# Hymba-style block: window pooling, RG-LRU branch, output projection, gated feed-forward

A Trainium2 kernel in raw Bass, and a series of changes to it. Each change is traced through the code, then its result is given.

The kernel normalises the input rows and projects them in column blocks. It runs a windowed-mean branch and a gated linear recurrence on the projections, then an output projection and a gated feed-forward. Matrix products run on pe, the large ones with operands split into `F32R` high and low parts; act copies the high parts and evaluates activations, dve and pool subtract to get low parts and do elementwise work, and the sync queue moves most of the data. Buffers sit at fixed offsets in one SBUF arena, many sharing bytes at different times, and PSUM is eight named banks. Nothing is scheduled automatically: each engine has its own instruction stream, and order between streams comes only from `then_inc` increments matched by `wait_ge` counts. The small tile `sp` carries the decay parameters: dve writes the absolute value of lambda to `sp[:, 0]`, act writes the exponential of its negative to `sp[:, 1]`, and `softplus` on dve turns that into the scales `sp[:, 6]` and `sp[:, 7]`.

## The inputs

The reference program's inputs, by name, type and shape:

~~~text
x: float32 [1, 1024, 1024]
ln1_g: float32 [1, 1024]
w_in: float32 [1, 1024, 1536]
pool_w: float32 [1, 4, 128, 128]
pool_scale: float32 [1, 512]
conv_w: float32 [1, 4, 512]
conv_b: float32 [1, 512]
w_a: float32 [1, 8, 64, 64]
b_a: float32 [1, 512]
w_i: float32 [1, 8, 64, 64]
b_i: float32 [1, 512]
lam: float32 [1, 512]
gn_pool_g: float32 [1, 512]
gn_lru_g: float32 [1, 512]
w_out: float32 [1, 1024, 1024]
ln2_g: float32 [1, 1024]
w_ffn_gate: float32 [1, 1024, 2816]
w_ffn_up: float32 [1, 1024, 2816]
w_ffn_down: float32 [1, 2816, 1024]
lnf_g: float32 [1024]
~~~

## The kernel

This version passes the check below. Parts that the changes do not touch are left out, as marked.

~~~python
from contextlib import ExitStack
import concourse.bass as bass
from concourse import mybir
F32 = mybir.dt.float32
F32R = mybir.dt.float32r
ALU = mybir.AluOpType
ACT = mybir.ActivationFunctionType
P = 128
KIB = 1024
def hymba_pool_rglru_block(nc, x, ln1_g, w_in, pool_w, pool_scale, conv_w, conv_b, w_a, b_a, w_i, b_i,
                           lam, gn_pool_g, gn_lru_g, w_out, ln2_g, w_gate, w_up, w_down, lnf_g, out):
    S, D = x.shape[1], x.shape[2]
    HALF = S // 2
    TT = S // P
    KT = D // P
    GW = pool_w.shape[1] * pool_w.shape[2]
    GT = GW // P
    TAPS = conv_w.shape[1]
    HD = w_a.shape[2]
    F = w_gate.shape[2]
    FT = F // P
    NP = FT // 2
    KH = KT // 2
    PAD = 16
    WINDOWS = (2, 4, 8, 16)
    EPS = 1e-6
    LRU_C = 8.0
    COLS = list(range(GT, 2 * GT)) + list(range(GT)) + list(range(2 * GT, 3 * GT))
    NC_IN = len(COLS)
    POOL0, GATE0 = GT, 2 * GT
    xf = x.rearrange("b s d -> (b s) d")
    outf = out.rearrange("b s d -> (b s) d")
    w_in_v = w_in[0].rearrange("(k p) n -> p k n", p=P)
    w_out_v = w_out[0].rearrange("(k p) n -> p k n", p=P)
    w_gate_v = w_gate[0].rearrange("(k p) n -> p k n", p=P)
    w_up_v = w_up[0].rearrange("(k p) n -> p k n", p=P)
    hid_ops = nc.dram_tensor("hid_ops", [NP, 7, P, HALF], F32, kind="Internal")
    with ExitStack() as ctx:
        BASE = (nc.sbuf_base + 255) // 256 * 256
        ctx.enter_context(nc.sbuf_tensor("arena", [P, 207 * 256], F32))
        def at(name, kib, shape, dt=F32):
            return nc.alloc_sbuf_tensor_at(name, shape, dt, offset=BASE + int(kib * KIB))
        h = at("h", 0, [P, TT, D])
        nT_hi = at("nT_hi", 32, [P, KT, S], F32R)
        nT_lo = at("nT_lo", 64, [P, KT, S], F32R)
        w_raw = at("w_raw", 96, [P, 2, KT, P])
        w_hi = [at(f"w_hi{s}", 104 + 4 * s, [P, KT, P], F32R) for s in range(2)]
        w_lo = [at(f"w_lo{s}", 112 + 4 * s, [P, KT, P], F32R) for s in range(2)]
        xc = [at(f"xc{s}", 120 + 4 * s, [P, S]) for s in range(2)]
        sumA = at("sumA", 128, [P, PAD + S])
        sumB = at("sumB", 132.125, [P, PAD + S])
        rg = at("rg", 136.25, [P, S])
        ig = at("ig", 140.25, [P, S])
        ag = at("ag", 144.25, [P, S])
        t2b = at("t2b", 148.25, [P, S])
        y = [at(f"y{g}", 152.25 + 16 * g, [P, GT, S]) for g in range(2)]
        gate_w = [at(f"gate_w{g}", 184.25 + 2 * g, [P, GT, P]) for g in range(2)]
        pool_ws = at("pool_ws", 188.25, [P, GT, P])
        ub = [at(f"ub{s}", 190.25 + 4.125 * s, [P, PAD + S]) for s in range(2)]
        wo_hi = [at(f"wo_hi{s}", 120 + 16 * s, [P, GT, 512], F32R) for s in range(2)]
        wo_lo = [at(f"wo_lo{s}", 128 + 16 * s, [P, GT, 512], F32R) for s in range(2)]
        xs2 = [at(f"xs2_{s}", 108 + 8 * s, [P, D]) for s in range(2)]
        raw = [at(f"raw{b}", (120, 152.25)[b], [P, KH, S]) for b in range(2)]
        T_lo = [at(f"T_lo{b}", (120, 152.25)[b], [P, KH, S], F32R) for b in range(2)]
        T_hi = [at(f"T_hi{b}", (136, 168.25)[b], [P, KH, S], F32R) for b in range(2)]
        gu_raw = [at(f"gu_raw{s}", 96 + 8 * s, [P, 2, KT, P]) for s in range(2)]
        RING = 4
        RING_AT = (184.25, 188.25, 192.25, 112)
        r_hi = [at(f"r_hi{s}", RING_AT[s], [P, KH, P], F32R) for s in range(RING)]
        r_lo = [at(f"r_lo{s}", RING_AT[s] + 2, [P, KH, P], F32R) for s in range(RING)]
        x_hi, x_lo = at("x_hi", 168.25, [P, KH, P], F32R), at("x_lo", 172.25, [P, KH, P], F32R)
        wsum = {name: at(f"wsum_{name}", 196.25 + 2 * j, [P, KH, P]) for j, name in enumerate(("S1", "S2", "S4"))}
        def blk(j):
            return 34 + 4 * j if j < 4 else 66 + 4 * (j - 4)
        m1 = at("m1", blk(0), [P, HALF])
        u2 = at("u2", blk(1), [P, HALF])
        u3 = at("u3", blk(2), [P, HALF])
        hid = [[at("hid00", 116, [P, HALF]), at("hid01", 118, [P, HALF])],
               [at("hid10", blk(3), [P, HALF]), at("hid11", blk(4), [P, HALF])]]
        hsum = {name: at(f"hsum_{name}", blk(5 + j), [P, HALF]) for j, name in enumerate(("S1", "S2", "S4"))}
        def part(base, first, tokens):
            return [base + 4 * (first + k) + 2 * tokens for k in range(KH)]
        FREE_RAW0 = [96 + 2 * j for j in range(4)]
        FREE_B11 = part(32, 0, 0) + part(64, 0, 0)
        FREE_T2 = part(168.25, 0, 1) + part(152.25, 0, 1)
        FREE_B21 = part(32, KH, 0) + part(64, KH, 0)
        FREE_T3 = part(136, 0, 1) + part(120, 0, 1)
        FREE_T1 = part(136, 0, 0) + part(120, 0, 0)
        FREE_T4 = part(168.25, 0, 0) + part(152.25, 0, 0)
        FREE_B22 = part(32, KH, 1) + part(64, KH, 1)
        FREE_END = [104, 106, 108, 110, 112, 114, 184.25, 186.25, 188.25]
        EARLY, STEPS = 4, 5
        RING_H = (FREE_RAW0 + FREE_END[0:1], FREE_B11[0:4] + FREE_END[1:2], FREE_B11[4:8] + FREE_END[2:3],
                  FREE_T2[0:4] + FREE_END[3:4], FREE_T2[4:8] + FREE_END[4:5])
        h_raw = [at(f"h_raw{s}", RING_H[0][s], [P, HALF]) for s in range(STEPS)]
        h_hi = [at(f"h_hi{s}", RING_H[1][s], [P, HALF], F32R) for s in range(STEPS)]
        h_lo = [at(f"h_lo{s}", RING_H[2][s], [P, HALF], F32R) for s in range(STEPS)]
        d_hi = [at(f"d_hi{s}", RING_H[3][s], [P, 512], F32R) for s in range(STEPS)]
        d_lo = [at(f"d_lo{s}", RING_H[4][s], [P, 512], F32R) for s in range(STEPS)]
        DN_AT = FREE_B21 + FREE_T3 + FREE_T1 + FREE_T4 + FREE_B22 + FREE_END[5:]
        DN_ORDER = [("11", k) for k in range(NP)] + [(b, k) for k in range(NP) for b in ("22", "12")] \
            + [("21", k) for k in range(NP)]
        dn = {bk: at(f"dn{bk[0]}_{bk[1]}", DN_AT[j], [P, 512]) for j, bk in enumerate(DN_ORDER)}
        fin_sq = at("fin_sq", 192.25, [P, D])
        g_row = at("g_row", 198.5, [P, D])
        rb = at("rb", 198.5, [P, HALF])
        diag = at("diag", 152.25, [P, HALF])
        ones_sq = at("ones_sq", 206.5, [P, P])
        ident = at("ident", 202.5, [P, P])
        vec = at("vec", 203, [P, 64])
        invp = at("invp", 203.25, [P, PAD])
        ones = at("ones", 203.375, [P, 8])
        ssq = at("ssq", 203.5, [P, 3 * TT])
        ssq_a = at("ssq_a", 203.625, [P, TT])
        var = at("var", 203.75, [P, 3 * TT])
        var_a = at("var_a", 203.875, [P, TT])
        sd = at("sd", 204, [P, 3 * TT])
        rstd = at("rstd", 204.25, [P, 3 * TT])
        tmp = at("tmp", 204.5, [P, 3 * TT])
        gvar = at("gvar", 204.75, [P, 2 * TT])
        gsd = at("gsd", 205, [P, 2 * TT])
        grstd = at("grstd", 205.25, [P, 2 * TT])
        sp = at("sp", 205.5, [P, 8, GT])
        dfix = at("dfix", 205.75, [P, PAD])
        early = at("early", 205.875, [P, 8])
        vrows = at("vrows", 206, [P, P])
        psum = [ctx.enter_context(nc.psum_tensor(f"bank{b}", [P, 512], F32)) for b in range(8)]
        pj, pg, pt = psum[0:4], psum[4:6], psum[6:8]
        def sem(name):
            return ctx.enter_context(nc.semaphore(name))
        x_in = [sem(f"x_in{t}") for t in range(TT)]
        rows_in, grow_in, small_in = sem("rows_in"), sem("grow_in"), sem("small_in")
        w_in_slot = [sem(f"w_in_slot{s}") for s in range(2)]
        wo_in = sem("wo_in")
        gu_in = [sem(f"gu_in{s}") for s in range(2)]
        hid_out = sem("hid_out")
        h_raw_in = [sem(f"h_raw_in{s}") for s in range(STEPS)]
        dn_in = {bk: sem(f"dn_in{bk[0]}_{bk[1]}") for bk in DN_ORDER}
        stored = sem("stored")
        consts = sem("consts")
        zeroed = sem("zeroed")
        w_lo_ok = sem("w_lo_ok")
        ix_ok = sem("ix_ok")
        ssum_ok = sem("ssum_ok")
        nlo_a_ok = sem("nlo_a_ok")
        r_lo_ok = sem("r_lo_ok")
        sq_ok = sem("sq_ok")
        sd_ok = sem("sd_ok")
        n_hi_ok = sem("n_hi_ok")
        w_hi_ok = sem("w_hi_ok")
        exp_ok = sem("exp_ok")
        vec_ok = sem("vec_ok")
        u_ok = sem("u_ok")
        u_first_ok = sem("u_first_ok")
        rb_ok = sem("rb_ok")
        gate_evac = sem("gate_evac")
        t2_ok = sem("t2_ok")
        sqrt_ok = sem("sqrt_ok")
        sq_a_ok = sem("sq_a_ok")
        fin_act_ok = sem("fin_act_ok")
        psq_ok = sem("psq_ok")
        lsq_ok = sem("lsq_ok")
        ys_hi_ok, wo_hi_ok = sem("ys_hi_ok"), sem("wo_hi_ok")
        raw_ok = sem("raw_ok")
        t_hi_ok = sem("t_hi_ok")
        r_hi_ok = sem("r_hi_ok")
        m1_ok = sem("m1_ok")
        silu1_ok, silu2_ok = sem("silu1_ok"), sem("silu2_ok")
        h_hi_ok, d_hi_ok = sem("h_hi_ok"), sem("d_hi_ok")
        a_ok = sem("a_ok")
        dve_step = sem("dve_step")
        abs_ok, decay_ok = sem("abs_ok"), sem("decay_ok")
        diag_ok = sem("diag_ok")
        var_ok = sem("var_ok")
        xs_ok = sem("xs_ok")
        n_lo_ok = sem("n_lo_ok")
        xc_ok = sem("xc_ok")
        clamp_ok = sem("clamp_ok")
        scan_ok = sem("scan_ok")
        d_ok = sem("d_ok")
        pool_y = sem("pool_y")
        lmul_ok = sem("lmul_ok")
        lru_y = sem("lru_y")
        ys_lo_ok, wo_lo_ok = sem("ys_lo_ok"), sem("wo_lo_ok")
        op_evac = sem("op_evac")
        nlo_b_ok = sem("nlo_b_ok")
        t_ok = sem("t_ok")
        t_lo_ok = sem("t_lo_ok")
        wsum_ok = sem("wsum_ok")
        u2_ok, u3_ok, c22_ok, c21_ok, c12_ok = (sem(n) for n in ("u2_ok", "u3_ok", "c22_ok", "c21_ok", "c12_ok"))
        hid1_ok, hid2_ok = sem("hid1_ok"), sem("hid2_ok")
        hsum_ok = sem("hsum_ok")
        h_lo_ok, d_lo_ok = sem("h_lo_ok"), sem("d_lo_ok")
        keep_ok = sem("keep_ok")
        var_a_ok = sem("var_a_ok")
        fin_g_ok = sem("fin_g_ok")
        dsum_ok = sem("dsum_ok")
        d_evac = sem("d_evac")
        fin_rstd_ok = sem("fin_rstd_ok")
        fin_ok = sem("fin_ok")
# ... lines 201 to 211 left out
        tail_ok = sem("tail_ok")
        VEC, row = {}, 0
        for name, rows in (("conv_w", TAPS * GT), ("conv_b", GT), ("b_a", GT), ("b_i", GT), ("lam", GT),
                           ("pool_scale", GT), ("gn_pool", GT), ("gn_lru", GT)):
            VEC[name] = row
            row += rows
        NROWS = row
        def v(name, j):
            return vec[:, VEC[name] + j:VEC[name] + j + 1]
        def f32(ap):
            return ap.bitcast(F32)
        def cols(c):
            return slice(c * P, (c + 1) * P)
        def half(i):
            return slice(i * HALF, (i + 1) * HALF)
        def padded(i):
            return slice(PAD + i * HALF, PAD + (i + 1) * HALF)
# ... lines 229 to 234 left out
        PRODUCTS = ("M1", "M6", "M2", "M7", "M5", "M4", "M3")
        A_OF = {"M1": "A11", "M6": "S2", "M2": "A12", "M7": "S3", "M5": "S1", "M4": "A22", "M3": "S4"}
        CHAIN = {"M1": 0, "M2": 0, "M6": 1, "M7": 1, "M4": 1, "M5": 2, "M3": 2}
        OPENS = ("M1", "M6", "M5")
        SECOND = ("M1", "M2", "M6", "M7", "M5", "M4", "M3")
        def products(f):
            return SECOND if f == 1 else PRODUCTS
        def entry(f, pr):
            return 4 + 7 * (f - 1) + products(f).index(pr)
        NE = 4 + 7 * (FT - 1)
        ENTRIES = [(0, a) for a in ("A11", "A12", "A21", "A22")] \
            + [(f, A_OF[pr]) for f in range(1, FT) for pr in products(f)]
        T_HI = [("T3", 0), ("T2", 0), ("T1", 0), ("T3", 1), ("T2", 1), ("T1", 1), ("T4", 0), ("T4", 1)]
        def done(n):
            return n + 2 if n < 4 else 1 if n == 4 else n + 1
        def slot(n):
            return n if n < 4 else (n - 5) % RING
        def hi_of(n):
            return x_hi if n == 4 else r_hi[slot(n)]
        def lo_of(n):
            return x_lo if n == 4 else r_lo[slot(n)]
        def before(n):
            return n - 5 if n < 9 else n - 4
        WSUMS = ("S1", "S3", "S2", "S4")
        def wsum_count(f, name):
            return 4 * (f - 1) + WSUMS.index(name) + 1
# ... lines 261 to 266 left out
        def chain_bank(f, c):
            return psum[(4 if f == 1 else 3 * (f % 2)) + c]
        NSTEP = 7 * NP
        DSUM_AT = {}
# ... lines 271 to 273 left out
        DSUMS = [nk for s in sorted(DSUM_AT) for nk in DSUM_AT[s]]
        DSUM_OF = {"M6": "T2", "M7": "T3", "M5": "T1", "M4": "T4"}
        def dsum_count(name, k):
            return DSUMS.index((name, k)) + 1
        D_BLOCK = {"M1": "11", "M6": "11", "M2": "21", "M7": "12", "M5": "12", "M4": "11", "M3": "22"}
        H_STORE = ("A11", "S2", "A12", "S3", "S1", "A22", "S4")
        D_QUAD = {"M6": (0, 1), "M2": (0, 0), "M7": (1, 1), "M5": (1, 1), "M4": (1, 0), "M3": (0, 1)}
        TAIL_K = range(NP - 4, NP)
        ADD_AT = {NP * (PRODUCTS.index(pr) + 1) + STEPS - 1 + m: (pr, m)
                  for pr in ("M6", "M2", "M7", "M5", "M4") for m in range(4)}
        KEEP_QUADS = ((0, 1), (1, 1), (1, 0))
        KEEP_AT = {NP + STEPS - 1: 1, NP + STEPS: 1, NP + STEPS + 1: 1, NP + STEPS + 2: 2, NP + STEPS + 3: 2,
                   NP + STEPS + 4: 2, NP + STEPS + 5: 2, NP + STEPS + 6: 1}
        FIN_ORDER = [4, 5, 6, 7, 0, 1, 2, 3]
        def quad(m, th, dh):
            return h[:, 4 * th + m, 512 * dh:512 * dh + 512]
        BATCHES = ((4, 6), (6, TT), (0, 4))
        NB = len(BATCHES)
        FIRST_PT = ((6, 7), (0, 1), (2, 3), (4, 5))
        def pt_of(n):
            return [psum[b] for b in (FIRST_PT[n] if n < 4 else (6, 7))]
        def sq_pos(n):
            return (n + 4) % TT if n < TT else n
        UNITS = [(0, 0), (1, 0), (0, 1), (1, 1)] + [(c, i) for c in range(2, NC_IN) for i in range(2)]
        def position(c, i):
            return UNITS.index((c, i))
        U_BY_ACT = [(c, i) for c, i in UNITS if i == 1 or not POOL0 <= c < GATE0]
        def u_count(c):
            return U_BY_ACT.index((c, 1)) + 1
        def after(c):
            return max(position(c, 0), position(c, 1)) + 1
        NCONST = 3 + 4 + PAD
        block = ctx.enter_context(nc.Block())
        @block.sync
        def _(sp_q):
            def load_w_in(c):
                if c >= 2:
                    sp_q.wait_ge(w_hi_ok, c - 1)
                    sp_q.wait_ge(w_lo_ok, c - 1)
                sp_q.dma_start(w_raw[:, c % 2], w_in_v[:, :, cols(COLS[c])]).then_inc(w_in_slot[c % 2], 16)
            def load_x(t):
                sp_q.dma_start(h[:, t, :], xf[cols(t), :]).then_inc(x_in[t], 16)
# ... lines 316 to 325 left out
            for name, src in (("conv_w", conv_w[0].rearrange("t (j p) -> (t j) p", p=P)),
                              ("conv_b", conv_b.rearrange("o (j p) -> (o j) p", p=P)),
                              ("b_a", b_a.rearrange("o (j p) -> (o j) p", p=P)),
                              ("b_i", b_i.rearrange("o (j p) -> (o j) p", p=P)),
                              ("lam", lam.rearrange("o (j p) -> (o j) p", p=P)),
                              ("pool_scale", pool_scale.rearrange("o (j p) -> (o j) p", p=P)),
                              ("gn_pool", gn_pool_g.rearrange("o (j p) -> (o j) p", p=P)),
                              ("gn_lru", gn_lru_g.rearrange("o (j p) -> (o j) p", p=P))):
                sp_q.dma_start(vrows[VEC[name]:VEC[name] + src.shape[0], :], src).then_inc(rows_in, 16)
            sp_q.wait_ge(zeroed, 2)
            for wt, dst in ((w_a, gate_w[0]), (w_i, gate_w[1])):
# ... lines 337 to 354 left out
            def load_gu(f):
                for w, view in enumerate((w_gate_v, w_up_v)):
                    sp_q.dma_start(gu_raw[f % 2][:, w], view[:, :, cols(f)]).then_inc(gu_in[f % 2], 16)
# ... lines 358 to 363 left out
            def put(p, name, src):
                sp_q.dma_start(hid_ops[p, H_STORE.index(name)], src).then_inc(hid_out, 16)
            def store_first(p):
                sp_q.wait_ge(hid1_ok, 2 * p + 2)
                put(p, "A11", hid[0][0][:])
                put(p, "A12", hid[1][0][:])
# ... lines 370 to 383 left out
            def load_h(s):
                sp_q.wait_ge(r_lo_ok, entry(FT - 2, "M3") + 1)
                sp_q.wait_ge(hid_out, 16 * 7 * (s + 1))
                sp_q.dma_start(h_raw[s][:], hid_ops[s, 0]).then_inc(h_raw_in[s], 16)
# ... lines 388 to 420 left out
            def step(ins):
                nonlocal steps
                steps += 1
                ins.then_inc(zeroed, 1)
                pool.wait_ge(zeroed, steps)
# ... lines 426 to 436 left out
            def split_w(c):
                pool.wait_ge(w_hi_ok, c + 1)
                pool.tensor_tensor(w_lo[c % 2][:], w_raw[:, c % 2], f32(w_hi[c % 2][:]), ALU.subtract)\
                    .then_inc(w_lo_ok, 1)
# ... lines 441 to 455 left out
            def add_lru_squares(g):
                pool.wait_ge(lsq_ok, g + 1)
                if g >= 2:
                    pool.wait_ge(ssum_ok, GT - 1 + g - 1)
                pool.tensor_tensor(ssum[1][:], ssum[1][:], rg[:], ALU.add).then_inc(ssum_ok, 1)
            add_lru_squares(1)
            def nT_lo_a(m):
                pool.wait_ge(raw_ok, 2 * m + 1)
                pool.wait_ge(n_hi_ok, 2 * (TT + m) + 1)
                pool.tensor_tensor(nT_lo[:, 0:KH, cols(m)], raw[0][:, :, cols(m)], f32(nT_hi[:, 0:KH, cols(m)]),
                                   ALU.subtract).then_inc(nlo_a_ok, 1)
            def split_entry(n):
                pool.wait_ge(r_hi_ok, n + 1)
                f, name = ENTRIES[n]
                pool.tensor_tensor(lo_of(n)[:], a_block(f, name), f32(hi_of(n)[:]), ALU.subtract)\
                    .then_inc(r_lo_ok, 1)
# ... lines 472 to 490 left out
        def _(act):
            def split_w(c):
                act.wait_ge(w_in_slot[c % 2], 16 * (c // 2 + 1))
                if c >= 2:
                    act.wait_ge(proj_ok, after(c - 2))
                act.copy(w_hi[c % 2][:], w_raw[:, c % 2]).then_inc(w_hi_ok, 1)
# ... lines 497 to 499 left out
                    bank = pt_of(n)[b]
                    if n >= TT:
                        act.copy(raw[b][:, :, cols(n % TT)], bank[:].rearrange("p (k n) -> p k n", k=4))\
                            .then_inc(raw_ok, 1)
                    act.copy(nT_hi[:, 4 * b:4 * b + 4, cols(n % TT)],
                             bank[:].rearrange("p (k n) -> p k n", k=4)).then_inc(n_hi_ok, 1)
            def squares(n, t, scratch):
                if sq_pos(n) > 0:
                    act.wait_ge(sq_ok, sq_pos(n))
                src_ = h[:, t, :] if n < TT or n >= 2 * TT else h[:, t, :].rearrange("p (a b) -> p a b", a=KH)
                act.activation(scratch, src_, ACT.Square, accum_out=ssq[:, n:n + 1]).then_inc(sq_ok, 1)
            def norm_sqrt(n, lo, hi):
                act.wait_ge(var_ok, n)
                act.activation(sd[:, lo:hi], var[:, lo:hi], ACT.Sqrt).then_inc(sd_ok, 1)
            def x_squares(t):
                act.wait_ge(x_in[t], 16)
                squares(t, t, sumA[:, PAD:])
            act.dma_start(g_row[:], ln1_g.to_broadcast([P, D])).then_inc(grow_in, 16)
            act.wait_ge(consts, NCONST)
            act.activation(early[:], ones[:], ACT.Sqrt)
            nT_hi_part(0)
            nT_hi_part(1)
            split_w(0)
            nT_hi_part(2)
            nT_hi_part(3)
            split_w(1)
            x_squares(4)
            x_squares(5)
            norm_sqrt(1, *BATCHES[0])
            x_squares(6)
            x_squares(7)
            norm_sqrt(2, *BATCHES[1])
            for t in range(4):
                nT_hi_part(4 + t)
                x_squares(t)
            norm_sqrt(3, *BATCHES[2])
            act.wait_ge(vT_ok, 1)
            act.copy(vec[:, 0:NROWS], pg[0][:, 0:NROWS]).then_inc(vec_ok, 1)
            act.wait_ge(bcast_ok, 1)
            act.wait_ge(xs_ok, TT)
            act.copy(rb[:], pg[1][:]).then_inc(rb_ok, 1)
            act.wait_ge(abs_ok, 1)
            act.activation(sp[:, 1], sp[:, 0], ACT.Exp, scale=-1.0).then_inc(exp_ok, 1)
            def evacuate(c, i):
                u = position(c, i)
                act.wait_ge(proj_ok, u + 1)
                if i == 0 and c >= 2:
                    if c < POOL0 + 2:
                        act.wait_ge(xc_ok, c - 1)
                    elif c < GATE0 + 2:
                        act.wait_ge(d_ok, c - 1 - POOL0)
                    else:
                        act.wait_ge(lmul_ok, c - 1 - GATE0)
                if i == 0:
                    act.wait_ge(u_first_ok, c + 1)
                if c < POOL0:
                    if i == 0 and c == 0:
                        act.wait_ge(xT_ok, 2 * TT)
                        act.wait_ge(vec_ok, 1)
                    if i == 0 and c >= 2:
                        act.wait_ge(gates_ok, 4 * (c - 1))
                        act.wait_ge(ix_ok, c - 1)
                    if i == 0:
                        src_ = ub[c % 2][:, padded(0)]
                    else:
                        src_ = pj[u % 4][:]
                        act.copy(ub[c % 2][:, padded(i)], src_)
                    act.activation(xc[c % 2][:, half(i)], src_, ACT.Identity,
                                   bias=v("conv_b", c), scale=v("conv_w", (TAPS - 1) * GT + c)).then_inc(u_ok, 1)
                elif c < GATE0:
                    if i == 1:
                        act.copy(ub[c % 2][:, padded(i)], pj[u % 4][:]).then_inc(u_ok, 1)
                else:
                    src_ = ub[c % 2][:, padded(0)] if i == 0 else pj[u % 4][:]
                    act.activation(ub[c % 2][:, padded(i)], src_, ACT.Gelu_apprx_tanh).then_inc(u_ok, 1)
            def sigmoids(j, i):
                for g, (dst, bias) in enumerate(((rg[:], "b_a"), (ig_ring[j % 2], "b_i"))):
                    n = 4 * j + 2 * i + g
                    act.wait_ge(gates_ok, n + 1)
                    if i == 0 and g == 0 and j > 0:
                        act.wait_ge(a_ok, j)
                    if i == 0 and g == 1 and j > 1:
                        act.wait_ge(scan_ok, j - 1)
                    act.activation(dst[:, half(i)], pg[n % 2][:], ACT.Sigmoid, bias=v(bias, j)).then_inc(gate_evac, 1)
            def decay(j):
# ... lines 585 to 587 left out
                if j > 0:
                    act.wait_ge(scan_ok, j)
                act.activation(t2, rg[:], ACT.Tanh, scale=sp[:, 6, j:j + 1]).then_inc(t2_ok, 1)
                act.activation(ag[:], rg[:], ACT.Exp, scale=sp[:, 7, j:j + 1]).then_inc(a_ok, 1)
            def root(j):
                act.wait_ge(clamp_ok, j + 1)
                act.activation(t2, t2, ACT.Sqrt).then_inc(sqrt_ok, 1)
            def pool_squares(p):
                for i in range(2):
                    w = 2 * p + i
                    act.wait_ge(poolmm_ok, w + 1)
                    if w == 0:
                        act.wait_ge(scan_ok, GT)
                    if p >= 2 and i == 0:
                        act.wait_ge(ssum_ok, p - 1)
                    dst = ssum[0] if p == 0 else rg
                    act.activation(dst[:, half(i)], pg[w % 2][:], ACT.Square, scale=v("pool_scale", p))\
                        .then_inc(psq_ok, 1)
            def lru_squares(g):
                act.wait_ge(lmul_ok, g + 1)
                if g >= 1:
                    act.wait_ge(ssum_ok, GT - 1 + g - 1)
                dst = ssum[1] if g == 0 else rg
                act.activation(dst[:], y[1][:, g, :], ACT.Square).then_inc(lsq_ok, 1)
            def split_wo(q):
                act.wait_ge(wo_in, 16 * (q + 1))
                if q == 0:
                    act.wait_ge(poolmm_ok, 2 * GT)
                elif q == 1:
                    act.wait_ge(ss_ok, 2)
                else:
                    act.wait_ge(op_ok, TT * (q - 1))
                act.copy(wo_hi[q % 2][:], wo_raw).then_inc(wo_hi_ok, 1)
            def group_sqrt(g):
                act.wait_ge(var_ok, NB + g + 1)
                act.activation(gsd[:, g * TT:(g + 1) * TT], gvar[:, g * TT:(g + 1) * TT], ACT.Sqrt).then_inc(sd_ok, 1)
            def y_hi_part(n):
                if n == 0:
                    act.wait_ge(proj_ok, 2 * (NC_IN - 1))
                    act.wait_ge(pool_y, 2 * GT)
                if n == 2 * TT:
                    act.wait_ge(lru_y, GT)
                if n >= 2:
                    act.wait_ge(op_ok, n - 1)
                act.copy(ys_hi[n % 2], y[n // (2 * TT)][:, :, cols(n % TT)]).then_inc(ys_hi_ok, 1)
            for c, i in UNITS[0:3]:
                evacuate(c, i)
            split_w(2)
            evacuate(*UNITS[3])
            split_w(3)
            sigmoids(0, 0)
            for c in range(2, NC_IN):
                if 0 <= c - 2 < GT:
                    sigmoids(c - 2, 1)
                    decay(c - 2)
                evacuate(c, 0)
                if 0 <= c - 2 < GT:
                    root(c - 2)
                if 0 <= c - POOL0 - 2 < GT:
                    pool_squares(c - POOL0 - 2)
                if c == NC_IN - 1:
                    y_hi_part(0)
                    y_hi_part(1)
                    group_sqrt(0)
                evacuate(c, 1)
                if c + 2 < NC_IN:
                    split_w(c + 2)
                if 0 <= c - 1 < GT:
                    sigmoids(c - 1, 0)
                if c - 1 >= GATE0:
                    lru_squares(c - 1 - GATE0)
                if c == NC_IN - 2:
                    split_wo(0)
            def hi_entry(n):
                f, name = ENTRIES[n]
                if name in WSUMS:
                    act.wait_ge(wsum_ok, wsum_count(f, name))
                else:
                    act.wait_ge(gu_in[f % 2], 32 * (f // 2 + 1))
                if n >= 5:
                    act.wait_ge(ent_ok, done(before(n)))
                elif n == RING - 1:
                    act.wait_ge(op_ok, 4 * TT)
                act.copy(hi_of(n)[:], a_block(f, name)).then_inc(r_hi_ok, 1)
            lru_squares(GT - 1)
            for n in range(2, 3 * TT + 1):
                y_hi_part(n)
                if n == 5:
                    split_wo(1)
                if n == 6:
                    group_sqrt(1)
                if n == TT + 1:
# ... lines 680 to 723 left out
            def copy_m1(f):
                if f >= 2:
                    act.wait_ge(hid1_ok, f)
                act.wait_ge(ent_ok, done(2) if f == 1 else done(entry(f, "M1")))
                act.copy(m1[:], chain_bank(f, 0)[:]).then_inc(m1_ok, 1)
# ... lines 729 to 770 left out
            def keep_m1(m):
                act.wait_ge(step_ok, NP)
                if m == 0:
                    act.wait_ge(hid_out, 16 * 7 * NP)
                act.copy(keep1[m][:], psum[m][:]).then_inc(keep1_ok, 1)
# ... lines 776 to 798 left out
            def first_squares(m):
                act.wait_ge(d_evac, 4 + m + 1)
                act.activation(fin_sq[:, 0:512], quad(m, 0, 0), ACT.Square, accum_out=ssq_a[:, m:m + 1])\
                    .then_inc(sq_a_ok, 1)
                act.wait_ge(sq_a_ok, m + 1)
            def last_squares(m):
                act.wait_ge(d_evac, 20 + m + 1)
                act.wait_ge(sq_ok, 2 * TT + 4 + m)
                act.activation(fin_sq[:, 0:512], quad(m, 0, 1), ACT.Square,
                               accum_out=ssq[:, 2 * TT + 4 + m:2 * TT + 5 + m]).then_inc(sq_ok, 1)
            def scale_out(j):
# ... lines 810 to 812 left out
                act.wait_ge(fin_g_ok, 4 + j + 1 if j < 4 else j - 3)
                act.activation(h[:, t, c], h[:, t, c], ACT.Copy, scale=rstd[:, 2 * TT + j:2 * TT + j + 1])\
                    .then_inc(fin_act_ok, 1)
            for s in range(EARLY, NSTEP):
# ... lines 817 to 828 left out
            def last_sqrt(m):
                norm_sqrt(NB + 2 + TT + 2 + m, 2 * TT + 4 + m, 2 * TT + 5 + m)
# ... lines 831 to 848 left out
        def _(dve):
            steps = finished = 0
            def step(ins):
                nonlocal steps
                steps += 1
                ins.then_inc(dve_step, 1)
                dve.wait_ge(dve_step, steps)
# ... lines 856 to 870 left out
            def variance(lo, hi):
                dve.wait_ge(sq_ok, sq_pos(hi - 1) + 1)
                dve.tensor_scalar(var[:, lo:hi], ssq[:, lo:hi], 1.0 / D, EPS, ALU.mult, ALU.add).then_inc(var_ok, 1)
            def norm_rsqrt(n, lo, hi, ready=None):
                dve.wait_ge(sd_ok, n)
                rsqrt(var[:, lo:hi], sd[:, lo:hi], rstd[:, lo:hi], tmp[:, lo:hi], ready)
# ... lines 877 to 885 left out
                    dve.wait_ge(x_in[n], 16)
                    dve.tensor_tensor(xs[n % 2][:], h[:, n, :], g_row[:], ALU.mult).then_inc(xs_ok, 1)
                else:
                    dve.scalar_tensor_tensor(out=xs[n % 2][:], in0=h[:, n % TT, :], scalar=rstd[:, n:n + 1],
                                             in1=g_row[:], op0=ALU.mult, op1=ALU.mult).then_inc(xs_ok, 1)
            def nT_lo_part(n):
                for b in range(2):
                    dve.wait_ge(n_hi_ok, 2 * n + b + 1)
                    dst = (slice(None), slice(4 * b, 4 * b + 4), cols(n % TT))
                    dve.tensor_tensor(nT_lo[dst], pt_of(n)[b][:].rearrange("p (k n) -> p k n", k=4), f32(nT_hi[dst]),
                                      ALU.subtract).then_inc(n_lo_ok, 1)
            def first_half(c):
                u = position(c, 0)
                dve.wait_ge(proj_ok, u + 1)
                dve.wait_ge(rb_ok, 1)
                dve.tensor_tensor(ub[c % 2][:, padded(0)], pj[u % 4][:], rb[:], ALU.mult).then_inc(u_first_ok, 1)
            dve.wait_ge(consts, NCONST)
            normalise(0, xc)
            normalise(1, xc)
            normalise(2, xc)
            nT_lo_part(0)
            normalise(3, xc)
            nT_lo_part(1)
            nT_lo_part(2)
            nT_lo_part(3)
            variance(*BATCHES[0])
            norm_rsqrt(1, *BATCHES[0])
            normalise(4, xc)
            normalise(5, xc)
            variance(*BATCHES[1])
            norm_rsqrt(2, *BATCHES[1])
            normalise(6, xc)
            nT_lo_part(4)
            normalise(7, xc)
            nT_lo_part(5)
            nT_lo_part(6)
            nT_lo_part(7)
            variance(*BATCHES[2])
            norm_rsqrt(3, *BATCHES[2])
            for t in range(4):
                dve.tensor_scalar(diag[:, cols(t)], ident[:], rstd[:, t:t + 1], None, ALU.mult).then_inc(diag_ok, 1)
            dve.wait_ge(vec_ok, 1)
            L0 = vec[:, VEC["lam"]:VEC["lam"] + GT]
            dve.scalar_tensor_tensor(out=sp[:, 0], in0=L0, scalar=-1.0, in1=L0, op0=ALU.mult, op1=ALU.max)\
                .then_inc(abs_ok, 1)
            first_half(0)
            first_half(1)
            def softplus():
                dve.wait_ge(vec_ok, 1)
                L = vec[:, VEC["lam"]:VEC["lam"] + GT]
                dve.wait_ge(exp_ok, 1)
                e, s1, s2, acc, pos = (sp[:, k] for k in range(1, 6))
                step(dve.tensor_scalar(s1, e, 2.0, None, ALU.add))
                step(dve.reciprocal(s1, s1))
                step(dve.tensor_tensor(s1, s1, e, ALU.mult))
                step(dve.tensor_tensor(s2, s1, s1, ALU.mult))
                step(dve.tensor_scalar(acc, s2, 1.0 / 19, None, ALU.mult))
                for k in range(17, 1, -2):
                    step(dve.scalar_tensor_tensor(out=acc, in0=acc, scalar=1.0 / k, in1=s2, op0=ALU.add, op1=ALU.mult))
                step(dve.scalar_tensor_tensor(out=acc, in0=acc, scalar=1.0, in1=s1, op0=ALU.add, op1=ALU.mult))
                step(dve.tensor_scalar(pos, L, -1.0, 0.0, ALU.mult, ALU.max))
                step(dve.scalar_tensor_tensor(out=acc, in0=acc, scalar=2.0, in1=pos, op0=ALU.mult, op1=ALU.add))
                dve.tensor_scalar(sp[:, 6], acc, LRU_C / 2, None, ALU.mult).then_inc(decay_ok, 1)
                dve.tensor_scalar(sp[:, 7], acc, -LRU_C, None, ALU.mult).then_inc(decay_ok, 1)
            def convolve(j):
                dve.wait_ge(u_first_ok, j + 1)
                dve.wait_ge(u_ok, u_count(j))
                for k in range(TAPS - 1):
                    off = PAD - (TAPS - 1) + k
                    ins = dve.scalar_tensor_tensor(out=xc[j % 2][:], in0=ub[j % 2][:, off:off + S],
                                                   scalar=v("conv_w", k * GT + j), in1=xc[j % 2][:],
                                                   op0=ALU.mult, op1=ALU.add)
                    if k < TAPS - 2:
                        step(ins)
                ins.then_inc(xc_ok, 1)
            def recur(j):
                dve.wait_ge(t2_ok, j + 1)
                dve.tensor_scalar(t2, t2, 0.0, None, ALU.max).then_inc(clamp_ok, 1)
                dve.wait_ge(sqrt_ok, j + 1)
                dve.wait_ge(a_ok, j + 1)
                step(dve.scalar_tensor_tensor(out=t2, in0=ag[:], scalar=1.0, in1=t2, op0=ALU.add, op1=ALU.mult))
                dve.wait_ge(ix_ok, j + 1)
                b = ig_ring[j % 2]
                step(dve.tensor_tensor(b, b, t2, ALU.mult))
                dve.tensor_tensor_scan(y[1][:, j, :], ag[:], b, 0.0, ALU.mult, ALU.add).then_inc(scan_ok, 1)
            def window_mean(p):
                w, src = WINDOWS[p], ub[p % 2]
                dve.wait_ge(u_first_ok, POOL0 + p + 1)
                dve.wait_ge(u_ok, u_count(POOL0 + p))
                if p == 0:
                    dve.wait_ge(scan_ok, GT - 1)
                cur, nxt, other = src, sumA, sumB
# ... lines 978 to 986 left out
                step(dve.scalar_tensor_tensor(out=dfix[:], in0=invp[:], scalar=1.0 / w, in1=cur[:, PAD:2 * PAD],
                                              op0=ALU.max, op1=ALU.mult))
                dve.tensor_tensor(d[:, 0:PAD], dfix[:], src[:, PAD:2 * PAD], ALU.subtract).then_inc(d_ok, 1)
            def pool_output(p):
# ... lines 991 to 995 left out
            def gate_lru(g):
                c = GATE0 + g
                dve.wait_ge(u_ok, u_count(c))
                dve.tensor_tensor(y[1][:, g, :], y[1][:, g, :], ub[c % 2][:, PAD:], ALU.mult).then_inc(lmul_ok, 1)
            def lru_gain(g):
                dve.wait_ge(lsq_ok, g + 1)
                dve.tensor_scalar(y[1][:, g, :], y[1][:, g, :], v("gn_lru", g), None, ALU.mult).then_inc(lru_y, 1)
            def split_wo(q):
                dve.wait_ge(wo_hi_ok, q + 1)
                dve.tensor_tensor(wo_lo[q % 2][:], wo_raw, f32(wo_hi[q % 2][:]), ALU.subtract).then_inc(wo_lo_ok, 1)
            def group_variance(g):
                dve.wait_ge(ss_ok, g + 1)
                dve.tensor_scalar(gvar[:, g * TT:(g + 1) * TT], pt[g][:, 0:TT], 1.0 / GW, EPS, ALU.mult, ALU.add)\
                    .then_inc(var_ok, 1)
            def group_rsqrt(g):
                dve.wait_ge(sd_ok, NB + g + 1)
                t = slice(g * TT, (g + 1) * TT)
                rsqrt(gvar[:, t], gsd[:, t], grstd[:, t], tmp[:, 0:TT])
# ... lines 1014 to 1054 left out
            def nT_lo_b(m):
                dve.wait_ge(raw_ok, 2 * m + 2)
                dve.wait_ge(n_hi_ok, 2 * (TT + m) + 2)
                dve.tensor_tensor(nT_lo[:, KH:KT, cols(m)], raw[1][:, :, cols(m)], f32(nT_hi[:, KH:KT, cols(m)]),
                                  ALU.subtract).then_inc(nlo_b_ok, 1)
            T_LO = [(t, g) for t in ("T2", "T3", "T1", "T4") for g in range(2)]
            def t_part(g, half_):
                return slice(HALF * half_ + 256 * g, HALF * half_ + 256 * g + 256)
# ... lines 1063 to 1142 left out
            def split_h(s):
                dve.wait_ge(h_hi_ok, s + 1)
                dve.tensor_tensor(h_lo[s % STEPS][:], h_raw[s % STEPS][:], f32(h_hi[s % STEPS][:]), ALU.subtract)\
                    .then_inc(h_lo_ok, 1)
# ... lines 1147 to 1234 left out
            def gain_first(m):
                dve.wait_ge(grow_in, 48)
                dve.wait_ge(sq_a_ok, m + 1)
                dve.tensor_tensor(quad(m, 0, 0), quad(m, 0, 0), g_row[:, 0:512], ALU.mult).then_inc(fin_g_ok, 1)
            def gain_whole(j):
                t = FIN_ORDER[j]
                dve.wait_ge(sq_ok, 2 * TT + j + 1)
                dve.tensor_tensor(h[:, t, :], h[:, t, :], g_row[:], ALU.mult).then_inc(fin_g_ok, 1)
# ... lines 1243 to 1253 left out
            for s in range(NSTEP):
# ... lines 1255 to 1269 left out
                if s == 5 * NP + STEPS + 4:
                    dve.wait_ge(sq_a_ok, 4)
                    dve.tensor_scalar(var_a[:, 0:4], ssq_a[:, 0:4], 1.0 / D, EPS, ALU.mult, ALU.add).then_inc(var_a_ok, 1)
                if s >= NSTEP - 3:
# ... lines 1274 to 1290 left out
        def _(pe):
# ... lines 1292 to 1327 left out
            def gates(j, i):
                if i == 0:
                    pe.wait_ge(xc_ok, j + 1)
                for g in range(2):
# ... lines 1332 to 1334 left out
                    if n == 0:
                        pe.wait_ge(vec_ok, 1)
                        pe.wait_ge(rb_ok, 1)
                        pe.wait_ge(small_in, 16 * 5)
# ... lines 1339 to 1378 left out
            def broadcast_roots():
                pe.wait_ge(diag_ok, 4)
                pe.matmul(pg[1][:], ones_sq[:], diag[:], start=True, stop=True).then_inc(bcast_ok, 1)
# ... lines 1382 to 1415 left out
            def weight_tile(n, k):
                return hi_of(n)[:, k], lo_of(n)[:, k]
            B_OF = {"M1": "B11", "M6": "T2", "M2": "B21", "M7": "T3", "M5": "T1", "M4": "T4", "M3": "B22"}
# ... lines 1419 to 1484 left out
            def down_pair(s, m):
                j = s % STEPS
                return h_hi[j][:, cols(m)], h_lo[j][:, cols(m)], d_hi[j][:], d_lo[j][:]
# ... lines 1488 to 1516 left out
_INS = ["x", "ln1_g", "w_in", "pool_w", "pool_scale", "conv_w", "conv_b", "w_a", "b_a", "w_i", "b_i", "lam",
        "gn_pool_g", "gn_lru_g", "w_out", "ln2_g", "w_ffn_gate", "w_ffn_up", "w_ffn_down", "lnf_g"]
def kernel(**inputs):
# ... lines 1520 to 1524 left out
    for name in _INS:
        a = np.ascontiguousarray(inputs[name])
        arrays[f"in_{name}"] = a
        args.append(nc.dram_tensor(f"in_{name}", a.shape, mybir.dt.from_np(a.dtype), kind="ExternalInput").ap())
    shape = inputs["x"].shape
    args.append(nc.dram_tensor("out_dram", shape, F32, kind="ExternalOutput").ap())
# ... lines 1531 to 1534 left out
~~~

## The check

Each version is built for the chip and then run in the instruction-level simulator with its race detector on. The run must end, and the outputs must be finite and agree with the reference within bounds. A version can fail by a data race (a PSUM bank conflict among them), a semaphore race, a deadlock, NaN or inf, wrong values, a read of memory that it has not written, or a refusal by the build. The simulator fills memory that was never written with NaN and refuses most reads of bytes that still belong to an earlier tile.

## Change 1, to the kernel above

~~~diff
--- before.py
+++ after.py
@@ -538,8 +538,6 @@
             act.wait_ge(bcast_ok, 1)
             act.wait_ge(xs_ok, TT)
             act.copy(rb[:], pg[1][:]).then_inc(rb_ok, 1)
-            act.wait_ge(abs_ok, 1)
-            act.activation(sp[:, 1], sp[:, 0], ACT.Exp, scale=-1.0).then_inc(exp_ok, 1)
             def evacuate(c, i):
                 u = position(c, i)
                 act.wait_ge(proj_ok, u + 1)
@@ -635,6 +633,8 @@
             split_w(2)
             evacuate(*UNITS[3])
             split_w(3)
+            act.wait_ge(abs_ok, 1)
+            act.activation(sp[:, 1], sp[:, 0], ACT.Exp, scale=-1.0).then_inc(exp_ok, 1)
             sigmoids(0, 0)
             for c in range(2, NC_IN):
                 if 0 <= c - 2 < GT:
@@ -924,15 +924,13 @@
             norm_rsqrt(3, *BATCHES[2])
             for t in range(4):
                 dve.tensor_scalar(diag[:, cols(t)], ident[:], rstd[:, t:t + 1], None, ALU.mult).then_inc(diag_ok, 1)
-            dve.wait_ge(vec_ok, 1)
-            L0 = vec[:, VEC["lam"]:VEC["lam"] + GT]
-            dve.scalar_tensor_tensor(out=sp[:, 0], in0=L0, scalar=-1.0, in1=L0, op0=ALU.mult, op1=ALU.max)\
-                .then_inc(abs_ok, 1)
             first_half(0)
             first_half(1)
             def softplus():
                 dve.wait_ge(vec_ok, 1)
                 L = vec[:, VEC["lam"]:VEC["lam"] + GT]
+                dve.scalar_tensor_tensor(out=sp[:, 0], in0=L, scalar=-1.0, in1=L, op0=ALU.mult, op1=ALU.max)\
+                    .then_inc(abs_ok, 1)
                 dve.wait_ge(exp_ok, 1)
                 e, s1, s2, acc, pos = (sp[:, k] for k in range(1, 6))
                 step(dve.tensor_scalar(s1, e, 2.0, None, ALU.add))
~~~

The change moves the write of `sp[:, 0]` on dve into `softplus`, and moves the `Exp` on act to just before `sigmoids(0, 0)`. Two things are to be checked: whether everything act waits for ahead of the moved `Exp` is signalled without dve first passing `exp_ok` in `softplus`, and whether `first_half` stays ordered after all it depends on without the `vec_ok` wait before it.

Ahead of the moved `Exp`, act evacuates units (0, 0), (1, 0), (0, 1) and (1, 1) and runs `split_w(2)` and `split_w(3)`. These wait for `proj_ok` at 1 to 4, `xT_ok`, `vec_ok`, `w_in_slot`, and `u_first_ok` at 1 and 2. The counter among them that dve raises is `u_first_ok`, in `first_half(0)` and `first_half(1)`, issued before `softplus` is defined. `xT_ok` and `proj_ok` come from pe, for rows that `normalise` and `nT_lo_part` on dve finish before `first_half(0)`. Both need only `proj_ok` and `rb_ok`, and act raises `rb_ok` before any evacuation. `convolve(0)` and `convolve(1)` ask `u_ok` for 3 and 4, which the same four evacuations supply. Act therefore reaches `act.wait_ge(abs_ok, 1)`. The write of `sp[:, 0]` stands ahead of `dve.wait_ge(exp_ok, 1)` and gives that one increment; the `Exp` then gives `exp_ok` its one.

`first_half` reads `pj[u % 4]` and `rb` and writes `ub`; it never touches `vec`. Its own waits, `proj_ok` at `u + 1` and `rb_ok` at 1, cover both inputs. The moved instruction does read `vec`, through `L`, and `softplus` opens with `dve.wait_ge(vec_ok, 1)`.

Verdict: it passes the check.

Result: the version passed the check.

## Change 2, to the kernel above

~~~diff
--- before.py
+++ after.py
@@ -538,8 +538,6 @@
             act.wait_ge(bcast_ok, 1)
             act.wait_ge(xs_ok, TT)
             act.copy(rb[:], pg[1][:]).then_inc(rb_ok, 1)
-            act.wait_ge(abs_ok, 1)
-            act.activation(sp[:, 1], sp[:, 0], ACT.Exp, scale=-1.0).then_inc(exp_ok, 1)
             def evacuate(c, i):
                 u = position(c, i)
                 act.wait_ge(proj_ok, u + 1)
@@ -635,6 +633,8 @@
             split_w(2)
             evacuate(*UNITS[3])
             split_w(3)
+            act.wait_ge(abs_ok, 1)
+            act.activation(sp[:, 1], sp[:, 0], ACT.Exp, scale=-1.0).then_inc(exp_ok, 1)
             sigmoids(0, 0)
             for c in range(2, NC_IN):
                 if 0 <= c - 2 < GT:
@@ -933,6 +933,8 @@
             def softplus():
                 dve.wait_ge(vec_ok, 1)
                 L = vec[:, VEC["lam"]:VEC["lam"] + GT]
+                dve.scalar_tensor_tensor(out=sp[:, 0], in0=L, scalar=-1.0, in1=L, op0=ALU.mult, op1=ALU.max)\
+                    .then_inc(abs_ok, 1)
                 dve.wait_ge(exp_ok, 1)
                 e, s1, s2, acc, pos = (sp[:, k] for k in range(1, 6))
                 step(dve.tensor_scalar(s1, e, 2.0, None, ALU.add))
~~~

The change moves the `Exp` on act to just before `sigmoids(0, 0)` and adds to `softplus` a second write of `sp[:, 0]`, which also increments `abs_ok`. Two things are to be checked: whether act's wait for `abs_ok` at 1 orders its read of `sp[:, 0]` against both writes, and whether act can reach the `Exp` without dve first passing `exp_ok`.

Two dve instructions now write `sp[:, 0]`: one with `in0=L0` before `first_half(0)`, one with `in0=L` inside `softplus`. Each increments `abs_ok`, so the counter ends at 2, while `act.wait_ge(abs_ok, 1)` passes on the first. Before the moved `Exp`, act has also waited for `u_first_ok` at 2, which `first_half(1)` raises; no printed wait ahead of the `Exp` names a later dve instruction. The `softplus` write follows `first_half(1)` on dve, and it stands before `dve.wait_ge(exp_ok, 1)`, so it does not wait for the `Exp` either. Act's read of `sp[:, 0]` and that second write are unordered, a data race on `sp`.

Both writes take the maximum of lambda and its negative from the same `vec` columns. A chip would read equal bytes either way; the check's race rule is what is broken.

At the second place, `abs_ok` reaches 1 before `first_half(0)`, and the two `u_first_ok` increments also precede `softplus`. Act gets to the `Exp` without dve passing `exp_ok`, so no circle of waits forms.

Verdict: it fails with a data race.

Result: the version failed with a data race.

~~~text
RaceCondition: Single-core race (core 0)
READ(sp_197) without proper synchronization with prior op WRITE(sp_197) which is DVE instruction #53, but this READ is only synchronized with DVE instructions through #49.
Prior Instruction I-2883 : DVE TensorScalarPtr wait:S[vec_ok]>=1 out=[dt.float32@sp_197_set:[[32, 128], [1, 4]]] in=[dt.float32@vec_184_set+28:[[64, 128], [1, 4]], -1, dt.float32@vec_184_set+28:[[64, 128], [1, 4]]] op0=AluOpType.mult reverse0=False op1=AluOpType.max reverse1=False apply_transpose=False is_tensor_scalar_addr=False is_scalar_tensor_tensor=True is_tensor_tensor_scan=False negate_second_output=False  update:S[abs_ok]++1
[cut]
~~~

## Change 3, to the kernel above

~~~diff
--- before.py
+++ after.py
@@ -635,6 +635,8 @@
             split_w(2)
             evacuate(*UNITS[3])
             split_w(3)
+            act.wait_ge(abs_ok, 1)
+            act.activation(sp[:, 1], sp[:, 0], ACT.Exp, scale=-1.0).then_inc(exp_ok, 1)
             sigmoids(0, 0)
             for c in range(2, NC_IN):
                 if 0 <= c - 2 < GT:
@@ -933,6 +935,8 @@
             def softplus():
                 dve.wait_ge(vec_ok, 1)
                 L = vec[:, VEC["lam"]:VEC["lam"] + GT]
+                dve.scalar_tensor_tensor(out=sp[:, 0], in0=L, scalar=-1.0, in1=L, op0=ALU.mult, op1=ALU.max)\
+                    .then_inc(abs_ok, 1)
                 dve.wait_ge(exp_ok, 1)
                 e, s1, s2, acc, pos = (sp[:, k] for k in range(1, 6))
                 step(dve.tensor_scalar(s1, e, 2.0, None, ALU.add))
~~~

The change adds a second `Exp` on act before `sigmoids(0, 0)` and a second write of `sp[:, 0]` at the start of `softplus`, keeping both originals. Two things are to be checked: whether act's waits for `abs_ok` at 1 order its reads of `sp[:, 0]` against both writes, and whether the wait for `exp_ok` at 1 orders `softplus`'s reads of `sp[:, 1]` against both `Exp` writes.

`abs_ok` now receives two increments, from the write with `in0=L0` before `first_half(0)` and from the write with `in0=L` in `softplus`. Both `Exp` instructions wait for it at 1. The early `Exp` is thereby ordered after the early write. The later one, before `sigmoids(0, 0)`, finds the count already met; the last dve signal act has waited for by then is `u_first_ok` at 2, from `first_half(1)`. The `softplus` write follows that on dve and precedes `dve.wait_ge(exp_ok, 1)`. Nothing orders the later `Exp`'s read of `sp[:, 0]` against it, a data race on `sp`.

The second place holds a second fault. `exp_ok` also gets two increments, and the wait at 1 passes on the early `Exp`, so `softplus` can read `sp[:, 1]` while the later `Exp` rewrites it. The first fault is met first: on dve the write of `sp[:, 0]` stands ahead of the reads of `e`, and the `Exp` takes its input before it stores its output.

Every rewrite stores values equal to the earlier ones, so a chip's numbers would survive; the race rule is broken.

Verdict: it fails with a data race.

Result: the version failed with a data race.

~~~text
RaceCondition: Single-core race (core 0)
READ(sp_197) without proper synchronization with prior op WRITE(sp_197) which is DVE instruction #53, but this READ is only synchronized with DVE instructions through #49.
Prior Instruction I-2885 : DVE TensorScalarPtr wait:S[vec_ok]>=1 out=[dt.float32@sp_197_set:[[32, 128], [1, 4]]] in=[dt.float32@vec_184_set+28:[[64, 128], [1, 4]], -1, dt.float32@vec_184_set+28:[[64, 128], [1, 4]]] op0=AluOpType.mult reverse0=False op1=AluOpType.max reverse1=False apply_transpose=False is_tensor_scalar_addr=False is_scalar_tensor_tensor=True is_tensor_tensor_scan=False negate_second_output=False  update:S[abs_ok]++1
[cut]
~~~
